# A change to a kernel

A Trainium2 kernel in Tile. Each change is traced through the code before it is run; then its result is given, and at the end why.

## The inputs

From the reference program:

~~~python
D_MODEL = 1024
BATCH = 1
SEQ = 512
DEPTH = 2
GRID_W = 64
CTX_LEN = 256
N_ADA = 9
EPS = 1e-6
NEG_INF = -1e30
ROPE_BASE = 10000.0
D_FF = ((8 * D_MODEL // 3 + 127) // 128) * 128
HEAD_DIM = 64
NA_HEADS = 4
NA_WIN_ROWS = 8
NA_WIN_COLS = 16
NA_QBLOCK_COLS = 16
NA_KBLOCK_COLS = 32
D_A = NA_HEADS * HEAD_DIM
GM_GROUPS = 4
GM_WIDTH = 64
GM_CHUNK = 128
D_B = GM_GROUPS * GM_WIDTH
DA_HEADS = 4
DA_QK_DIM = 64
DA_V_DIM = 2 * DA_QK_DIM
DA_QBLOCK = 128
D_C = DA_HEADS * DA_V_DIM
D_QK_C = DA_HEADS * 2 * DA_QK_DIM
D_MIX = D_A + D_B + D_C
SPLIT_SIZES = (D_A, D_A, D_A, D_B, D_B, D_QK_C, D_QK_C, D_C)
SPLIT_POINTS = (D_A, 2 * D_A, 3 * D_A, 3 * D_A + D_B, 3 * D_A + 2 * D_B,
                3 * D_A + 2 * D_B + D_QK_C, 3 * D_A + 2 * D_B + 2 * D_QK_C)
D_IN = 3 * D_A + 2 * D_B + 2 * D_QK_C + D_C
kernel_name = "hybrid_natten_gmlp_diffattn_dit_block"
_first_inputs = setup_inputs
_narrow_inputs = setup_inputs
~~~

The reference program's inputs, by name, type and shape:

~~~text
x: float32 [1, 512, 1024]
c: float32 [1, 1024]
ctx: float32 [1, 256, 1024]
c_ctx: float32 [1024]
w_ada: float32 [2, 1024, 9216]
b_ada: float32 [2, 9216]
ffn1_w1: float32 [2, 1024, 2816]
ffn1_w3: float32 [2, 1024, 2816]
ffn1_w2: float32 [2, 2816, 1024]
w_in: float32 [2, 1024, 2816]
w_out: float32 [2, 1024, 1024]
na_rpb: float32 [2, 4, 15, 31]
gm_ws: float32 [2, 4, 128, 128]
gm_bs: float32 [2, 4, 128]
gm_norm: float32 [2, 4, 64]
da_lq1: float32 [2, 64]
da_lk1: float32 [2, 64]
da_lq2: float32 [2, 64]
da_lk2: float32 [2, 64]
da_subln: float32 [2, 128]
ffn2_w1: float32 [2, 1024, 2816]
ffn2_w3: float32 [2, 1024, 2816]
ffn2_w2: float32 [2, 2816, 1024]
final_norm: float32 [1024]
~~~

## The kernel

This version passes the check below. Parts that the changes do not touch are left out, as marked.

~~~python
import math
from contextlib import ExitStack
import numpy as np
import concourse.bass as bass
import concourse.tile as tile
from concourse import mybir
from concourse._compat import with_exitstack
from concourse.masks import make_identity
F32 = mybir.dt.float32
F32R = mybir.dt.float32r
AF = mybir.ActivationFunctionType
ALU = mybir.AluOpType
AX = mybir.AxisListType
PSUM = bass.MemoryType.PSUM
DRAM = bass.MemoryType.DRAM
P = 128
D = 1024
NK = D // P
DFF = 2816
NF = DFF // P
LAT = 512
CTX = 256
TOK = LAT + CTX
DEPTH = 2
NH = 4
GRID = 64
EPS = 1e-6
NEG = -1e30
UB = 6
UW = UB * P
AW = 512
NADA = 9 * NK
LEAD = 2 * NK
OFF = {"qa": 0, "ka": 256, "va": 512, "ub": 768, "vb": 1024, "qd": 1280, "kd": 1792, "vd": 2304}
KC0 = [min(max(16 * j - 8, 0), GRID - 32) for j in range(4)]
CL = (0, LAT, 0)
CC = (LAT, CTX, 1)
CLA = (0, 256, 0)
CLB = (256, 256, 0)
GROUPS = [[0, 1]] + [list(range(a, a + 4)) for a in range(2, NF, 4)]
def ffn_steps():
    seq = [("up2", [0, 1])]
    nxt = 2
    for g in GROUPS:
        while nxt <= min(g[-1] + 1, NF - 1):
            seq.append(("up", [nxt]))
            nxt += 1
        seq.append(("down", g))
    return seq
def att_blocks(l):
    c0 = {n: o // P for n, o in OFF.items()}
    seq = []
    for k in range(NK):
        seq += [("win", l, 0, k, c0["va"]), ("win", l, 0, k, c0["va"] + 1)]
        seq += [("win", l, 0, k, c0["qa"]), ("win", l, 0, k, c0["ka"])]
    def nat(name, i):
        return [("win", l, 0, k, c0[name] + 2 * i + j) for k in range(NK) for j in range(2)]
    def col(name, i):
        return [("win", l, 0, k, c0[name] + i) for k in range(NK)]
    seq += nat("vb", 0) + col("ub", 0) + col("ub", 1) + col("qa", 1) + col("ka", 1)
    for h in range(NH):
        if h % 2 == 0:
            seq += nat("vd", h // 2)
        seq += col("kd", h) + col("qd", h)
    for part in (range(0, 4), range(4, NK)):
        for d in range(NK):
            seq += [("wout", l, 0, k, d) for k in part]
    return seq
def stream_order():
    order = []
    for l in range(DEPTH):
        for which in (1, 2):
            for kind, ffs in ffn_steps():
                if kind == "up2":
                    for k in range(NK):
                        for ff in ffs:
                            order += [("w1", l, which, k, ff), ("w3", l, which, k, ff)]
                elif kind == "up":
                    for w in ("w1", "w3"):
                        order += [(w, l, which, k, ffs[0]) for k in range(NK)]
                else:
                    for d in range(NK):
                        order += [("w2", l, which, ff, d) for ff in ffs]
# ... lines 84 to 86 left out
ORDER = stream_order()
POS = {b: i for i, b in enumerate(ORDER)}
NU = -(-len(ORDER) // UB)
class Weights:
    def __init__(self, nc, big, rawp, src):
        self.nc, self.big, self.rawp, self.src = nc, big, rawp, src
        self.raw, self.tiles = {}, {}
        self.dma_at = self.conv_at = self.cur = 0
        self.ahead_by = 4
    def _dma(self, u):
        while self.dma_at <= min(u, NU - 1):
            t = self.rawp.tile([P, UW], F32, name="wraw", tag="raw")
            self.nc.sync.dma_start(out=t, in_=self.src[self.dma_at])
            self.raw[self.dma_at] = t
            self.dma_at += 1
    def _conv(self, u):
        nc = self.nc
        while self.conv_at <= min(u, NU - 1):
            self._dma(self.conv_at + 2)
            raw = self.raw.pop(self.conv_at)
            t = self.big.tile([P, 2, UW], F32R, name="w", tag="T6")
            nc.scalar.activation(t[:, 0], raw, AF.Copy)
            nc.gpsimd.tensor_tensor(t[:, 1], raw, t[:, 0].bitcast(F32), ALU.subtract)
            self.tiles[self.conv_at] = t
            self.conv_at += 1
    def ahead(self, limit=None):
        if self.conv_at <= self.cur + (self.ahead_by if limit is None else limit):
            self._conv(self.conv_at)
    def get(self, key, n=1):
        i = POS[key]
        u, o = divmod(i, UB)
        self.cur = max(self.cur, u)
        self._conv(u)
        t = self.tiles[u]
        return t[:, 0, o * P : (o + n) * P], t[:, 1, o * P : (o + n) * P]
@with_exitstack
def trunk(ctx: ExitStack, tc, a, out):
    nc = tc.nc
    big = ctx.enter_context(tc.tile_pool(name="big", bufs=27))
    rawp = ctx.enter_context(tc.tile_pool(name="rawp", bufs=5))
    tmpp = ctx.enter_context(tc.tile_pool(name="tmpp", bufs=6))
    accp = ctx.enter_context(tc.tile_pool(name="accp", bufs=2))
    cst = ctx.enter_context(tc.tile_pool(name="cst", bufs=1))
    sml = ctx.enter_context(tc.tile_pool(name="sml", bufs=4))
    psA = ctx.enter_context(tc.tile_pool(name="psA", bufs=2, space=PSUM))
    psB = ctx.enter_context(tc.tile_pool(name="psB", bufs=4, space=PSUM))
    drp = ctx.enter_context(tc.tile_pool(name="drp", bufs=1, space=DRAM))
    ctx.enter_context(tc.manual_schedule())
    def t6(shape, dt, name):
        return big.tile(shape, dt, name=name, tag="T6")
    def tmp(n, name="tmp"):
        return tmpp.tile([P, n], F32, name=name, tag="tmp")
    def bank(shape=(P, 512), name="bk"):
        return psB.tile(list(shape), F32, name=name, tag="B")
    def banks(name="bks"):
        return psA.tile([P, 2, 512], F32, name=name, tag="A")
    def small(n, name):
        return sml.tile([P, n], F32, name=name, tag=name)
    def f(ap):
        return ap.bitcast(F32)
    def touch(func):
        nc.scalar.activation(spare, ones[:, 0:1], func)
    def split(hi, lo, src, scale=None):
        if scale is None:
            nc.scalar.activation(hi, src, AF.Copy)
            nc.vector.tensor_tensor(lo, src, f(hi), ALU.subtract)
        else:
            nc.scalar.activation(hi, src, AF.Copy, scale=scale)
            nc.vector.scalar_tensor_tensor(lo, src, scale, f(hi), ALU.mult, ALU.subtract)
    def mm3(o, s, m, first, last):
        nc.tensor.matmul(o, s[0], m[0], start=first, stop=False)
        nc.tensor.matmul(o, s[0], m[1], start=False, stop=False)
        nc.tensor.matmul(o, s[1], m[0], start=False, stop=last)
    def pair(t, cols, rows=slice(None)):
        return t[rows, 0, cols], t[rows, 1, cols]
    ident = cst.tile([P, P], F32, name="ident")
    make_identity(nc, ident)
    ones = cst.tile([P, P], F32, name="ones")
    nc.vector.memset(ones, 1.0)
    spare = cst.tile([P, 1], F32, name="spare")
    mhalf = cst.tile([P, 24], F32, name="mhalf")
    nc.vector.memset(mhalf, -0.5)
    cT = cst.tile([P, NK, 2], F32, name="cT")
    cpad = tmp(NK * 32, "cpad").rearrange("p (k w) -> p k w", w=32)
    nc.vector.memset(cpad, 0.0)
    sel = cst.tile([P, 2], F32, name="sel")
    nc.vector.tensor_reduce(sel, ident.rearrange("p (j w) -> p w j", w=32)[:, 0:2], AX.X, ALU.add)
    cB = cst.tile([P, 2, 2, AW], F32, name="cB")
    part = cst.tile([P, NK, 4], F32, name="part")
    bada = cst.tile([P, DEPTH, 72], F32, name="bada")
    modT = [cst.tile([P, 72, 2], F32, name=f"modT{l}") for l in range(DEPTH)]
    s1 = [cst.tile([P, 3, NK, 2], F32, name=f"s1_{l}") for l in range(DEPTH)]
    gt = [cst.tile([P, 3, NK, 2], F32, name=f"gt_{l}") for l in range(DEPTH)]
    fin = cst.tile([P, NK], F32, name="fin")
    subg = cst.tile([P, DEPTH], F32, name="subg")
    lam = cst.tile([P, DEPTH], F32, name="lam")
    nc.sync.dma_start(out=cT, in_=a["cT"])
    nc.sync.dma_start(out=bada, in_=a["badaT"])
    class Ada:
        def __init__(self):
            self.units = [(l, n) for l in range(DEPTH) for n in range(NADA)][LEAD:]
            self.at = self.dma_at = 0
            self.raw = {}
            self.done = {(0, m) for m in range(2)}
        def fetch(self, u):
            while self.dma_at <= min(u, len(self.units) - 1):
                l, n = self.units[self.dma_at]
                t = t6([P, 3, AW], F32, "araw")
                nc.sync.dma_start(out=t[:, 0:2], in_=a["wadaT"][l, n])
                self.raw[self.dma_at] = t
                self.dma_at += 1
        def unit(self):
            if self.at >= len(self.units):
                return
            l, n = self.units[self.at]
            self.fetch(self.at)
            raw = self.raw.pop(self.at)
            self.at += 1
            for v in range(2):
                for h in range(2):
                    nc.vector.tensor_tensor_reduce(
                        out=raw[:, 2],
                        in0=raw[:, h],
                        in1=cB[:, v, h],
                        op0=ALU.mult,
                        op1=ALU.add,
                        scale=1.0,
                        scalar=0.0,
                        accum_out=part[:, n % NK, 2 * v + h : 2 * v + h + 1],
                    )
            if n % NK == NK - 1:
                m = n // NK
                sums = small(2 * NK, "asum")
                halves = part.rearrange("p c (v h) -> p c v h", h=2)
                s2 = sums.rearrange("p (c v) -> p c v", v=2)
                nc.vector.tensor_tensor(s2, halves[:, :, :, 0], halves[:, :, :, 1], ALU.add)
                self.store(l, NK * m, NK, sums)
                self.done.add((l, m))
        def store(self, l, c0, n, src):
            nc.vector.tensor_tensor(
                modT[l][:, c0 : c0 + n, :],
                src.rearrange("p (c v) -> p c v", v=2),
                bada[:, l, c0 : c0 + n, None].to_broadcast([P, n, 2]),
                ALU.add,
            )
        def need(self, l, m):
            while (l, m) not in self.done:
                self.unit()
            self.derive(l, m, 0, NK)
        def derive(self, l, m, k0, n):
            src = modT[l][:, 8 * m + k0 : 8 * m + k0 + n, :]
            if m % 3 == 1:
                nc.vector.tensor_scalar(s1[l][:, m // 3, k0 : k0 + n], src, 1.0, None, ALU.add)
            elif m % 3 == 2:
                nc.vector.tensor_scalar(gt[l][:, m // 3, k0 : k0 + n], src, 1.0 if m == 5 else 0.5, None, ALU.mult)
    ada = Ada()
    W = Weights(nc, big, rawp, a["wst"])
    X = [None] * 4
    def xs(d, ch):
        return X[d // 2][:, d % 2, ch[0] : ch[0] + ch[1]]
    class Norm:
        def __init__(self, ch):
            self.ch = ch
            self.acc = accp.tile([P, ch[1]], F32, name="acc", tag="acc")
            self.n, self.sq = 0, None
        def add(self, src):
            n = self.ch[1]
            if self.n == 0:
                nc.scalar.activation(self.acc, src, AF.Square)
            else:
                sq = tmp(n, "sq")
                nc.scalar.activation(sq, src, AF.Square)
                self.push()
                self.sq = sq
            self.n += 1
        def push(self):
            if self.sq is not None:
                nc.vector.tensor_tensor(self.acc, self.acc, self.sq, ALU.add)
                self.sq = None
        def root(self, count):
            self.push()
            nt = self.ch[1] // P
            self.bc = ps = bank(name="bc")
            for t in range(nt):
                nc.tensor.matmul(ps[:, t : t + 1], self.acc[:, t * P : (t + 1) * P], ones[:, 0:1], start=True, stop=True)
            self.rs = rstd(ps[:, 0:nt], nt, count)
        def spread(self):
            spread(self.rs, self.ch[1] // P, self.bc)
    def rstd(src, n, count):
        ms = small(24, "ms")
        nc.vector.tensor_scalar(ms[:, 0:n], src, 1.0 / count, EPS, ALU.mult, ALU.add)
        rs = small(24, "rs")
        nc.gpsimd.tensor_tensor(rs[:, 0:n], ms[:, 0:n], mhalf[:, 0:n], ALU.pow)
        return rs
    def diag(rs, n, c0=0):
        dg = tmp(512, "dg")
        nc.vector.tensor_tensor(
            dg[:, 0 : n * P].rearrange("p (t q) -> p t q", q=P),
            ident[:, None, :].to_broadcast([P, n, P]),
            rs[:, c0 : c0 + n, None].to_broadcast([P, n, P]),
            ALU.mult,
        )
        return dg
    def spread(rs, n, ps):
        dg = diag(rs, n)
        nc.tensor.matmul(ps[:, 0 : n * P], ones, dg[:, 0 : n * P], start=True, stop=True)
        return ps
    def norm_gen(nm, xn, l, sub, run=NK):
        c0, n, v = nm.ch
        nm.root(D)
        yield
        nm.spread()
        yield
        sh = [modT[l][:, 24 * sub + k, v : v + 1] for k in range(NK)]
        last = None
        def low(k, val):
            hi, lo = pair(xn[k], slice(c0, c0 + n))
            nc.vector.scalar_tensor_tensor(lo, val, sh[k], f(hi), ALU.add, ALU.subtract)
        for k in range(NK):
            val = tmp(n, "val")
            nc.vector.scalar_tensor_tensor(val, xs(k, nm.ch), s1[l][:, sub, k, v : v + 1], nm.bc[:, 0:n], ALU.mult, ALU.mult)
            nc.scalar.activation(xn[k][:, 0, c0 : c0 + n], val, AF.Identity, bias=sh[k])
            if last is not None:
                low(*last)
                yield
            last = (k, val)
            if k % run == run - 1:
                low(*last)
                last = None
                yield
    def drain(g):
        for _ in g:
            pass
    class Prep:
        def __init__(self, chs, l=None, sub=None):
            self.chs, self.l, self.sub = chs, l, sub
            if l is not None:
                ada.need(l, 3 * sub)
                ada.need(l, 3 * sub + 1)
                self.xn = new_xn()
            self.gens = []
        def start(self, nm):
            nm.push()
            self.gens.append(norm_gen(nm, self.xn, self.l, self.sub))
        def tick(self, seg, step):
            for c, g in enumerate(self.gens):
                n = 0
                if len(self.chs) > 2:
                    n = step in (1, 6) if seg == c + 1 else seg == c + 2
                elif c == 0:
                    n = (0, 1, 0, 0, 1, 1, 1, 1)[step] if seg == 1 else 2
                elif seg == 2:
                    n = (0, 0, 0, 1, 0, 1, 4, 4)[step]
                for _ in range(n):
                    next(g, None)
        def finish(self, c):
            drain(self.gens[c])
    PACE, PACE0 = (0, 1, 1), (2, 1, 1)
    def up_tail(ps1, ps3, n, g, c0):
        s = tmp(n, "silu")
        nc.scalar.activation(s, ps1, AF.Silu)
        nc.vector.tensor_tensor(s, s, ps3, ALU.mult)
        hi, lo = pair(g, slice(c0, c0 + n))
        split(hi, lo, s)
    def up2_gen(l, which, ffs, ch, xn, G):
        c0, n, v = ch
        ps = [banks("up") for _ in ffs]
        touch(AF.Silu)
        for k in range(NK):
            for i, ff in enumerate(ffs):
                for w in range(2):
# ... lines 358 to 369 left out
    def up_gen(l, which, ff, ch, xn, G):
        c0, n, v = ch
        if n > 256:
            ps = banks("up")
        else:
            ps = bank((P, 2, 256), "upc")
        for w in range(2):
            for k in range(NK):
                mm3(
                    ps[:, w, 0:n],
                    W.get((("w1", "w3")[w], l, which, k, ff)),
                    pair(xn[k], slice(c0, c0 + n)),
                    k == 0,
                    k == NK - 1,
                )
                if k % 4 == 3:
                    W.ahead()
                    if w and k == NK - 1:
                        up_tail(ps[:, 0, 0:n], ps[:, 1, 0:n], n, G[ff], c0)
                    yield
    def gate_add(ps, l, sub, d, ch):
        x = xs(d, ch)
        nc.vector.scalar_tensor_tensor(x, ps, gt[l][:, sub, d, ch[2] : ch[2] + 1], x, ALU.mult, ALU.add)
    def down_gen(l, which, ffs, ch, G, nm):
        c0, n, v = ch
        sub = 0 if which == 1 else 2
        for d in range(NK):
            ps = bank(name="dn")
            for i, ff in enumerate(ffs):
                mm3(
                    ps[:, 0:n],
                    W.get(("w2", l, which, ff, d)),
                    pair(G[ff], slice(c0, c0 + n)),
                    i == 0,
                    i == len(ffs) - 1,
                )
            W.ahead()
            gate_add(ps[:, 0:n], l, sub, d, ch)
            if nm is not None:
                nm.add(xs(d, ch))
            yield
    def new_xn():
        return [t6([P, 2, TOK], F32R, "xn") for _ in range(NK)]
    def ffn(l, which, whole, prep, after, per, late=None):
        sub = 0 if which == 1 else 2
        G = {}
        W.ahead_by = 4
        xn, chs = prep.xn, prep.chs
        hooks = NF - 2 + len(GROUPS) - 1
        stop = min(ada.at + (4 if late else 0) + per[0] + (per[1] + per[2]) * hooks, len(ada.units))
        def more(n):
            for _ in range(n):
                if ada.at < stop:
                    ada.unit()
            ada.fetch(min(ada.at + 1, stop - 1))
        for kind, ffs in ffn_steps():
            if kind == "up2":
                for ff in ffs:
                    G[ff] = t6([P, 2, TOK], F32R, "g")
                for c, ch in enumerate(chs):
                    seg = len(chs) + c
                    if c == 0 or late is not None:
                        for step, _ in enumerate(up2_gen(l, which, ffs, ch, xn, G)):
                            if step < NK:
                                prep.tick(seg, step)
                            if c and step % 2:
                                more(1)
                        if c == 0 and late is not None:
                            G[2] = t6([P, 2, TOK], F32R, "g")
                            for step, _ in enumerate(up_gen(l, which, 2, ch, xn, G)):
                                prep.tick(0, step)
                    else:
                        prep.finish(c)
                        for i, ff in enumerate(ffs):
                            for step, _ in enumerate(up_gen(l, which, ff, ch, xn, G)):
                                prep.tick(seg, 4 * i + step)
                if late is not None:
                    late()
                more(per[0])
            elif kind == "up":
                begun = ffs[0] in G
                if not begun:
                    G[ffs[0]] = t6([P, 2, TOK], F32R, "g")
                for ch in whole[1:] if begun else whole:
                    drain(up_gen(l, which, ffs[0], ch, xn, G))
                    more(per[1 if ch is CL else 2])
            elif ffs[-1] < NF - 1:
                if ffs[0] == 0:
                    ada.need(l, 3 * sub + 2)
                for ch in whole:
                    drain(down_gen(l, which, ffs, ch, G, None))
                    more(per[1 if ch is CL else 2])
                for ff in ffs:
                    del G[ff]
            else:
                xn.clear()
                nxt = after()
                for c, ch in enumerate(nxt.chs):
                    nm = Norm(ch)
                    for step, _ in enumerate(down_gen(l, which, ffs, ch, G, nm)):
                        nxt.tick(c, step)
                    nxt.start(nm)
                return nxt
    class Filler:
        def __init__(self):
            self.queue, self.timed, self.done = [], [], set()
            self.cur = None
            self.credit, self.ratio = 0.0, 1.0
        def add(self, tag, gen):
            self.queue.append((tag, gen))
        def step(self):
            for t in list(self.timed):
                t[0] -= 1
# ... lines 483 to 485 left out
            if self.cur is None:
                if not self.queue:
                    return None
                self.cur = self.queue.pop(0)
            cost = next(self.cur[1], None)
            if cost is None:
                self.done.add(self.cur[0])
# ... lines 493 to 495 left out
        def until(self, tag):
            while tag not in self.done:
                self.step()
        def spend(self, cost):
            self.credit += cost * self.ratio
            while self.credit > 0:
                c = self.step()
                if c is None:
                    return
                self.credit -= c
        def later(self, n, fn):
            self.timed.append([n, fn])
        def finish(self):
            while self.step() is not None or self.timed:
                pass
    def attention(l, prep, after):
        xn = prep.xn
        both = l < DEPTH - 1
        W.ahead_by = 2
        lam_init = 0.8 - 0.6 * math.exp(-0.3 * l)
        xsave = drp.tile([4, P, 2, TOK], F32, name=f"xsave{l}")
        msave = drp.tile([4, P, 2, TOK], F32, name=f"msave{l}")
        vsave = drp.tile([LAT, 2, 256], F32, name=f"vsave{l}")
        qch = [CL, CC] if both else [CL]
        ncol = TOK if both else LAT
        F = Filler()
        def save(tile_, i):
            nc.sync.dma_start(out=msave[i, :, :, 0:ncol], in_=f(tile_[:, :, 0:ncol]))
        def cols(ch):
            return slice(ch[0], ch[0] + ch[1])
        def wkey(name, k, i=0):
            return ("win", l, 0, k, OFF[name] // P + i)
        def nat_mm(ps, tt, k, name, i):
            mm3(ps, pair(xn[k], slice(tt * P, (tt + 1) * P)), W.get(wkey(name, k, 2 * i), 2), k == 0, k == NK - 1)
        def col_mm(ps, ch, k, name, i):
            mm3(ps[:, 0 : ch[1]], W.get(wkey(name, k, i)), pair(xn[k], cols(ch)), k == 0, k == NK - 1)
        def nat_gen(name, i, tts, use):
            for tt in tts:
                ps = bank(name="nat")
                for k in range(NK):
                    nat_mm(ps[:, 0:256], tt, k, name, i)
                    if k == 4:
                        W.ahead()
                use(tt, ps[:, 0:256])
                yield 2620
        def col_gen(name, i, chs, use):
            for ch in chs:
                ps = bank(name="tp")
                for k in range(NK):
                    col_mm(ps, ch, k, name, i)
                    if k % 4 == 3:
                        W.ahead()
                        if ch is CL and k == 3:
                            yield 2590
                use(ch, ps[:, 0 : ch[1]])
                yield 2600
        stage = [t6([P, 2, 2, 256], F32R, "vst") for _ in range(2)]
        vac = t6([P, 2, 2, 256], F32R, "vac")
        qa, ka = {}, {}
        mixa, mixb, mixc = {}, {}, {}
        def va_use(tt, ps):
            dst = stage[tt // 2][:, tt % 2] if tt < 4 else vac[:, tt - 4]
            split(dst[:, 0], dst[:, 1], ps)
        def qk_use(t, scale):
            def use(ch, ps):
                c0, n, v = ch
                hi, lo = pair(t, cols(ch))
                if scale is not None and v == 0:
                    q = tmp(n, "qj")
                    r = n // GRID
                    nc.scalar.activation(
# ... lines 567 to 577 left out
        def qk_na(i):
            qa[i], ka[i] = t6([P, 2, TOK], F32R, "qa"), t6([P, 2, TOK], F32R, "ka")
            return qk_use(qa[i], 0.125), qk_use(ka[i], None)
        use_q, use_k = qk_na(0)
        for c, ch in enumerate(prep.chs):
# ... lines 583 to 623 left out
        class NaUnit:
            def __init__(self, th, j, ctxq):
                self.th, self.j, self.ctxq, self.o = th, j, ctxq, None
                self.cost = 1700 if ctxq else 3500
            def prefetch(self):
                if not self.ctxq:
                    self.bias = rawp.tile([P, 3, 256], F32, name="nbias", tag="raw")
                    nc.sync.dma_start(out=self.bias, in_=a["nab"][l, self.th, self.j])
# ... lines 632 to 674 left out
            def s0b(self):
                n = 256 if self.ctxq else 512
                rs = small(2, "nrs")
                nc.vector.reciprocal(rs, self.ss)
                for h in range(2):
                    nc.vector.tensor_scalar(self.p[h][:, 0:n], self.p[h][:, 0:n], rs[:, h : h + 1], None, ALU.mult)
            def s1(self):
                nk = 2 if self.ctxq else 4
                self.pt = [t6([P, 4, 256], F32R, "npt") for _ in range(2)]
                for k0 in range(0, nk, 2):
                    ps = bank((P, 2, 256), "nat")
                    for i in range(2):
                        for h in range(2):
                            nc.tensor.transpose(
                                ps[:, i, h * P : (h + 1) * P], self.p[h][:, (k0 + i) * P : (k0 + i + 1) * P], ident
                            )
                    split(self.pt[0][:, k0 : k0 + 2], self.pt[1][:, k0 : k0 + 2], ps)
                self.p = None
# ... lines 693 to 734 left out
        def vb_use(tt, ps):
            nc.scalar.activation(gv[:, tt], ps, AF.Gelu)
            sq = tmp(256, "gsq")
            nc.scalar.activation(sq, gv[:, tt], AF.Square)
            nc.vector.tensor_reduce(sums[:, 4 * tt : 4 * tt + 4], sq.rearrange("p (g w) -> p g w", w=64), AX.X, ALU.add)
        def ub_use(i):
            def use(ch, ps):
                nc.scalar.activation(gu[:, i, cols(ch)], ps, AF.Gelu)
            return use
        def qk1_gen():
            uq, uk = qk_na(1)
            yield from col_gen("qa", 1, qch, uq)
            yield from col_gen("ka", 1, [CL, CC], uk)
# ... lines 748 to 753 left out
        def load_windows():
            src = vsave.rearrange("(h r c) e d -> h r c (e d)", h=2, c=GRID)
            for j in range(4):
                for half in range(2):
                    i = 2 * j + half
                    for r in range(4):
                        nc.sync.dma_start(
                            out=f(vaw[i // 3][32 * r : 32 * r + 32, i % 3]).rearrange("p e d -> p (e d)"),
                            in_=src[half, r, KC0[j] : KC0[j] + 32],
                        )
        load_windows()
        rs = rstd(sums[:, 0 : 4 * nt], 4 * nt, 64)
# ... lines 766 to 806 left out
        def vd_gen(i):
            vd[i] = [t6([P, 3, 2, 256], F32R, "vd") for _ in range(2)]
            def use(tt, ps):
                dst = vd[i][tt // 3][:, tt % 3]
                split(dst[:, 0], dst[:, 1], ps)
            yield from nat_gen("vd", i, range(6), use)
# ... lines 813 to 826 left out
                def turn():
                    nc.gpsimd.tensor_tensor(sw, sw, rope[:, 1], ALU.mult)
                    nc.vector.tensor_tensor(r, r, rope[:, 0], ALU.mult)
                def add():
                    nc.vector.tensor_tensor(r, r, sw, ALU.add)
                    nc.scalar.activation(hi, r, AF.Copy)
                def low():
                    nc.vector.tensor_tensor(lo, r, f(hi), ALU.subtract)
                    store[h] = t
                    F.done.add(f"{name}{h}")
# ... lines 837 to 845 left out
        def shared_bank(name, of):
            box = {}
            def get(j):
                if of(j) not in box:
                    box[of(j)] = bank((P, 2, 256), name)
                return box[of(j)]
            return get
        units = []
# ... lines 854 to 862 left out
        first.o, units[0] = units[0].o, first
        pts, craw = {}, {}
        class DiffUnit:
            def __init__(self, h, qt, last):
                self.h, self.qt, self.last, self.ctxq = h, qt, last, qt >= 4
                self.n = 256 if self.ctxq else TOK
                self.cost = 1900 if self.ctxq else 3600
            def prefetch(self):
                pass
            def s0(self):
# ... lines 873 to 877 left out
                rows = [slice(0, 64), slice(64, 128)]
                self.e = t6([P, 2, TOK], F32, "e")
                self.ss = small(2, "dss")
                nmx = small(2, "dmx")
                parts = ((0, 0, 0), (0, 1, 1), (1, 0, 2))
                if self.ctxq:
                    ps = banks("sc")
                    for x, y, z in parts:
                        for c in range(2):
                            nc.tensor.matmul(
                                ps[:, c, 0:256], q[rows[c], x, qc], k[rows[c], y, LAT:TOK], start=z == 0, stop=z == 2
                            )
                    nc.vector.tensor_reduce(nmx, ps[:, :, 0:256], AX.X, ALU.max, negate=True)
                    for c in range(2):
                        nc.scalar.activation(
# ... lines 893 to 896 left out
                for x, y, z in parts:
                    for ks in (slice(0, LAT), slice(LAT, TOK)):
                        for c in range(2):
                            nc.tensor.matmul(pss[c][:, ks], q[rows[c], x, qc], k[rows[c], y, ks], start=z == 0, stop=z == 2)
                for c in range(2):
                    nc.vector.tensor_reduce(nmx[:, c : c + 1], pss[c][:, 0:TOK], AX.X, ALU.max, negate=True)
                    nc.scalar.activation(
                        self.e[:, c], pss[c][:, 0:TOK], AF.Exp, bias=nmx[:, c : c + 1], accum_out=self.ss[:, c : c + 1]
                    )
            def s0b(self):
                n = self.n
                rs = small(2, "drs")
                nc.vector.reciprocal(rs, self.ss)
                e0, e1 = self.e[:, 0, 0:n], self.e[:, 1, 0:n]
                nc.vector.tensor_scalar(e1, e1, rs[:, 1:2], lam[:, l : l + 1], ALU.mult, ALU.mult)
                nc.vector.scalar_tensor_tensor(e0, e0, rs[:, 0:1], e1, ALU.mult, ALU.subtract)
            def s1(self):
                key = (self.h, self.qt // 2)
                if key not in pts:
                    pts[key] = [t6([P, 6, 256], F32R, "pt") for _ in range(2)]
                hi, lo = pts[key]
                q0 = (self.qt % 2) * P
                nkt = self.n // P
                for k0 in range(0, nkt, 3):
                    m = min(3, nkt - k0)
                    ps = bank(name="dt")
                    for i in range(m):
                        nc.tensor.transpose(
                            ps[:, i * P : (i + 1) * P], self.e[:, 0, (k0 + i) * P : (k0 + i + 1) * P], ident
                        )
# ... lines 927 to 929 left out
            def s2(self):
# ... lines 931 to 936 left out
                for i, tt in enumerate(kts):
                    v = [vd[h // 2][tt // 3][:, tt % 3, e, (h % 2) * P : (h % 2) * P + P] for e in range(2)]
                    mm3(o[:, 0:256], v, (hi[:, i], lo[:, i]), i == 0, i == len(kts) - 1)
                c0 = (self.qt - 1) * P
                nc.scalar.activation(craw[h][:, c0 : c0 + 256], o[:, 0:256], AF.Copy)
                if self.last:
                    qd.pop(h)
                    kd.pop(h)
                    if h % 2:
                        vd.pop(h // 2)
                    tails.append(sub_norm(h))
        class Lazy(dict):
            def __missing__(self, i):
                self[i] = t6([P, 2, TOK], F32, "craw")
                return self[i]
        crt = Lazy()
        for h in range(NH):
            qts = ([4, 5] if both else []) + list(range(4))
            units += [DiffUnit(h, qt, qt == qts[-1]) for qt in qts]
        def sub_norm(h):
            src = craw.pop(h)
            m = t6([P, 2, TOK], F32R, "mixc")
            parts = [(0, 4)] + ([(4, 2)] if both else [])
            sqs = []
            for t0, n in parts:
                sqs.append(tmp(512, "ssq"))
                nc.scalar.activation(sqs[-1][:, 0 : n * P], src[:, t0 * P : (t0 + n) * P], AF.Square)
            yield
            st = bank(name="sst")
            for (t0, n), sq in zip(parts, sqs):
                for t in range(n):
                    nc.tensor.matmul(st[:, t0 + t : t0 + t + 1], sq[:, t * P : (t + 1) * P], ones[:, 0:1], start=True, stop=True)
            del sqs, sq
            nn = 6 if both else 4
            rs = rstd(st[:, 0:nn], nn, P)
            yield
            for t0, n in parts:
                dg = diag(rs, n, t0)
                yield
                bc = bank(name="sbc")
                nc.tensor.matmul(bc[:, 0 : n * P], ones, dg[:, 0 : n * P], start=True, stop=True)
                c = slice(t0 * P, (t0 + n) * P)
                val = tmp(512, "sval")
                nc.vector.scalar_tensor_tensor(
                    val[:, 0 : n * P], src[:, c], subg[:, l : l + 1], bc[:, 0 : n * P], ALU.mult, ALU.mult
                )
                nc.scalar.activation(m[:, 0, c], val[:, 0 : n * P], AF.Copy)
                yield
                nc.vector.tensor_tensor(m[:, 1, c], val[:, 0 : n * P], f(m[:, 0, c]), ALU.subtract)
                del val, dg
            if h % 2:
                del crt[h // 2]
            mixc[h] = m
        mixes = [None] * NK
        def reload_mixes():
            for i, k in ((0, 2), (1, 3), (2, 0), (3, 1)):
                mixes[k] = t6([P, 2, TOK], F32R, "mix")
                nc.sync.dma_start(out=f(mixes[k][:, :, 0:ncol]), in_=msave[i, :, :, 0:ncol])
            yield 0.0
        def reload_x():
            for k in range(NK):
                xn[k] = None
            for d2 in range(4):
                X[d2] = t6([P, 2, TOK], F32, "x")
                nc.sync.dma_start(out=X[d2], in_=xsave[d2])
            ada.need(l, 5)
            yield 5000.0
        def out_tile(d, ch, part):
            c0, n, v = ch
            ps = bank(name="op")
            for i, k in enumerate(part):
                mm3(ps[:, 0:n], W.get(("wout", l, 0, k, d)), pair(mixes[k], slice(c0, c0 + n)), i == 0, i == len(part) - 1)
            W.ahead()
            gate_add(ps[:, 0:n], l, 1, d, ch)
        def out_gen():
            for d in range(NK):
                for ch in qch:
                    out_tile(d, ch, range(0, 4))
                    yield 2600 if ch is CL else 1310
        F.queue.insert(len(F.queue) - 1, ("mixes", reload_mixes()))
        F.add("x", reload_x())
        F.add("outa", out_gen())
        tails = []
        N = len(units)
        fill = 104000.0 + (21000.0 if both else 0.0)
        F.ratio = 0.86 * fill / sum(u.cost for u in units)
        F.credit = 0.0
        for i in range(N + 2):
            if i + 1 < N:
                units[i + 1].prefetch()
            if i < N:
                units[i].s0()
            cost = units[min(i, N - 1)].cost
            F.spend(cost / 2)
            if 0 <= i - 2:
                units[i - 2].s2()
            F.spend(cost / 2)
            if i < N:
                units[i].s0b()
            if 0 <= i - 1 < N:
                units[i - 1].s1()
            for t in list(tails):
                if next(t, t) is t:
                    tails.remove(t)
        del vaw, vac
        while tails:
            F.step()
            for t in list(tails):
                if next(t, t) is t:
                    tails.remove(t)
        F.finish()
        del rope
        for h in range(NH):
            mixes[4 + h] = mixc[h]
        nxt = after()
        for c, ch in enumerate(nxt.chs):
            nm = Norm(ch)
            for d in range(NK):
                out_tile(d, ch, range(4, NK))
                nm.add(xs(d, ch))
                nxt.tick(c, d)
            nxt.start(nm)
        return nxt
    nc.scalar.activation(cT, cT, AF.Silu)
    nc.vector.tensor_copy(cpad[:, :, 0:2], cT)
    for d2 in range(4):
        X[d2] = t6([P, 2, TOK], F32, "x")
        nc.sync.dma_start(out=X[d2][:, :, 0:LAT], in_=a["xT"][:, 2 * d2 : 2 * d2 + 2, 0:LAT])
    first, rows, lv = {}, {}, []
    def fetch_first(c):
        first[c] = [t6([P, 2, AW], F32, "ada0") for _ in range(4)]
        for i, t in enumerate(first[c]):
            nc.sync.dma_start(out=t, in_=a["wada"][c, 2 * i : 2 * i + 2].rearrange("k p n -> p k n"))
    def first_ada(c):
        ps = bank(name="ada0ps")
        for k in range(NK):
            j = k % 4
            nc.tensor.matmul(
                ps[32 * j : 32 * j + 32],
                cpad[:, k, :],
                first[c][k // 2][:, k % 2],
                start=k < 4,
                stop=k >= 4,
                tile_position=(0, 32 * j),
            )
        del first[c]
        row = tmp(AW, "adarow")
        nc.scalar.activation(row, ps, AF.Copy)
        rows[c] = row
    def first_map(c):
        row = rows.pop(c)
        ps = bank(name="ada0t")
        for i in range(4):
            nc.tensor.matmul(ps[:, 2 * i : 2 * i + 2], row[:, i * P : (i + 1) * P], sel, start=True, stop=True)
        for m in range(2):
            ada.store(0, 8 * m + 2 * c, 2, ps[:, 4 * m : 4 * m + 4])
        ada.derive(0, 1, 2 * c, 2)
    for c in range(3):
        fetch_first(c)
        W._dma(c)
    nL, nC = Norm(CL), Norm(CC)
    for d in range(NK):
        nL.add(xs(d, CL))
    nL.push()
    xn = new_xn()
    gL, gC = norm_gen(nL, xn, 0, 0, 2), norm_gen(nC, xn, 0, 0)
    def begin():
        next(gL)
        next(gL)
        first_ada(0)
        W.ahead()
        fetch_first(3)
        W._dma(3)
        for d2 in range(4):
            nc.sync.dma_start(out=X[d2][:, :, LAT:TOK], in_=a["xT"][:, 2 * d2 : 2 * d2 + 2, LAT:TOK])
        W._dma(4)
        nc.sync.dma_start(out=cB, in_=a["cB"])
        for l in range(DEPTH):
            lv.append(tmp(256, "lv"))
            nc.sync.dma_start(out=lv[l], in_=a["lamv"][l])
        nc.sync.dma_start(out=fin, in_=a["finT"])
        nc.sync.dma_start(out=subg, in_=a["subg"])
        first_map(0)
        next(gL)
        next(gL)
        first_ada(1)
        yield
        for c in range(1, 4):
            first_map(c)
            next(gL)
            next(gL)
            yield
            if c < 3:
                first_ada(c + 1)
                yield
        for d in range(0, NK, 4):
            for e in range(d, d + 4):
                nC.add(xs(e, CC))
            yield
        nC.push()
        nc.scalar.activation(cB, cB, AF.Silu)
        yield
        yield from gC
    class First(Prep):
        def __init__(self):
            super().__init__([CL, CC])
            self.xn = xn
            self.g = begin()
            next(self.g)
        def tick(self, seg, step):
            for _ in range((1, 0, 1, 4)[step] if seg == 0 else 1):
                next(self.g, None)
        def finish(self, c):
            drain(self.g)
    def lambdas():
        for l in range(DEPTH):
            init = 0.8 - 0.6 * math.exp(-0.3 * l)
            dots = small(2, "dots")
            for i in range(2):
                pr = tmp(64, "lpr")
                nc.vector.tensor_tensor(
                    pr, lv[l][:, 128 * i : 128 * i + 64], lv[l][:, 128 * i + 64 : 128 * i + 128], ALU.mult
                )
                nc.vector.tensor_reduce(dots[:, i : i + 1], pr, AX.X, ALU.add)
            nc.scalar.activation(dots, dots, AF.Exp)
            nc.vector.scalar_tensor_tensor(lam[:, l : l + 1], dots[:, 0:1], init, dots[:, 1:2], ALU.add, ALU.subtract)
            nc.vector.tensor_scalar(subg[:, l : l + 1], subg[:, l : l + 1], 1.0 - init, None, ALU.mult)
        lv.clear()
    class Last(Prep):
        def start(self, nm):
            nm.push()
            self.gens.append(self.tail(nm))
        def tail(self, nm):
            c0, n, v = nm.ch
            nm.root(D)
            yield
            nm.spread()
            yield
            for d in range(NK):
                o = tmp(n, "o")
                nc.vector.scalar_tensor_tensor(o, xs(d, nm.ch), fin[:, d : d + 1], nm.bc[:, 0:n], ALU.mult, ALU.mult)
                nc.sync.dma_start(out=out[d * P : (d + 1) * P, c0 : c0 + n], in_=o)
                yield
    full, thirds, halves = [CL, CC], [CLA, CLB, CC], [CLA, CLB]
    prep = First()
    for l in range(DEPTH):
        last = l == DEPTH - 1
        prep = ffn(l, 1, full, prep, lambda: Prep(thirds, l, 1), *((PACE,) if l else (PACE0, lambdas)))
        prep = attention(l, prep, lambda: Prep(halves if last else thirds, l, 2))
        if last:
            prep = ffn(l, 2, [CL], prep, lambda: Last(halves), (0, 0, 0))
            for c in range(2):
                prep.finish(c)
        else:
            prep = ffn(l, 2, full, prep, lambda: Prep(thirds, l + 1, 0), PACE)
def _pack(i):
    f32 = np.float32
# ... lines 1194 to 1202 left out
    tokens = np.concatenate([i["x"][0], i["ctx"][0]], 0)
    xT = tokens.T.reshape(NK, P, TOK).transpose(1, 0, 2)
    cT = np.stack([i["c"][0], i["c_ctx"]], -1).reshape(NK, P, 2).transpose(1, 0, 2)
    lead = np.concatenate([np.r_[256 * c : 256 * c + 256, D + 256 * c : D + 256 * c + 256] for c in range(4)])
    wada = i["w_ada"][0][:, lead].reshape(NK, P, 4, AW).transpose(2, 0, 1, 3)
    wadaT = i["w_ada"].transpose(0, 2, 1).reshape(DEPTH, NADA, P, 2, AW)
    cB = np.broadcast_to(np.stack([i["c"][0], i["c_ctx"]]).reshape(1, 2, 2, AW), (P, 2, 2, AW))
    rows, kh = LAT // GRID, 8
    nab = np.zeros((DEPTH, 2, 4, P, 3, kh * 32), f32)
    r = np.arange(rows)
    dr = np.arange(kh)[None, :] - r[:, None] + 7
    for j in range(4):
# ... lines 1215 to 1220 left out
        b = np.where(inw[None, None, None, :, None, :], b, f32(NEG))
        nab[:, :, j, :, 0:2] = b.reshape(DEPTH, 2, 2, P, kh * 32).transpose(0, 1, 3, 2, 4)
    t = np.arange(LAT)
    fr = (f32(10000.0) ** (-np.arange(16, dtype=f32) / f32(16))).astype(f32)
    ang = np.concatenate([(t // GRID).astype(f32)[:, None] * fr, (t % GRID).astype(f32)[:, None] * fr], -1)
    cos, sin = np.cos(ang).T, np.sin(ang).T
    rope = np.stack([np.tile(cos, (4, 1)), np.concatenate([-sin, sin, -sin, sin], 0)], 1).astype(f32)
    gmn = np.broadcast_to(i["gm_norm"].reshape(DEPTH, 1, 256), (DEPTH, P, 256))
    wsT = i["gm_ws"].transpose(0, 3, 1, 2).reshape(DEPTH, P, 4 * P)
    bsb = np.repeat(i["gm_bs"].reshape(DEPTH, 2, 2, P), 64, axis=2).transpose(0, 2, 1, 3).reshape(DEPTH, P, 2 * P)
    lamv = np.concatenate([i["da_lq1"], i["da_lk1"], i["da_lq2"], i["da_lk2"]], -1)
    lamv = np.broadcast_to(lamv[:, None, :], (DEPTH, P, 256))
    return {
        "wst": wst.reshape(NU, P, UW),
# ... lines 1235 to 1238 left out
        "cB": cB,
        "badaT": i["b_ada"].reshape(DEPTH, 72, P).transpose(2, 0, 1),
        "nab": nab,
        "rope": rope,
# ... lines 1243 to 1249 left out
def kernel(**inputs):
# ... lines 1251 to 1254 left out
    aps = {
        k: nc.dram_tensor(f"in_{k}_dram", v.shape, mybir.dt.from_np(v.dtype), kind="ExternalInput").ap()
        for k, v in arrays.items()
    }
    out = nc.dram_tensor("out_dram", (D, LAT), F32, kind="ExternalOutput").ap()
    with tile.TileContext(nc) as tc:
        trunk(tc, aps, out)
    r = _run(nc, [{f"in_{k}_dram": v for k, v in arrays.items()}], core_ids=[0])
# ... lines 1263 to 1265 left out
~~~

## The check

Each version is built for the chip and then run in the instruction-level simulator with its race detector on. The run must end, and the outputs must be finite and agree with the reference within bounds. A version can fail by a data race, a semaphore race, a deadlock, NaN or inf, wrong values, a read of memory that it has not written, or a refusal by the build. The simulator fills memory that was never written with NaN and refuses most reads of bytes that still belong to an earlier tile. Tile gives a tile its slot at its first write; tiles of one tag take their slots in the order in which the code first writes them, while other ready work may be reordered; a deadlock over slots is found when the kernel is built.

## Change 1, to the kernel above

~~~diff
--- before.py
+++ after.py
@@ -270,8 +270,12 @@
             for t in range(nt):
                 nc.tensor.matmul(ps[:, t : t + 1], self.acc[:, t * P : (t + 1) * P], ones[:, 0:1], start=True, stop=True)
             self.rs = rstd(ps[:, 0:nt], nt, count)
+        def diag(self):
+            self.dg = diag(self.rs, self.ch[1] // P)
         def spread(self):
-            spread(self.rs, self.ch[1] // P, self.bc)
+            n = self.ch[1]
+            nc.tensor.matmul(self.bc[:, 0:n], ones, self.dg[:, 0:n], start=True, stop=True)
+            self.dg = None
     def rstd(src, n, count):
         ms = small(24, "ms")
         nc.vector.tensor_scalar(ms[:, 0:n], src, 1.0 / count, EPS, ALU.mult, ALU.add)
@@ -287,13 +291,11 @@
             ALU.mult,
         )
         return dg
-    def spread(rs, n, ps):
-        dg = diag(rs, n)
-        nc.tensor.matmul(ps[:, 0 : n * P], ones, dg[:, 0 : n * P], start=True, stop=True)
-        return ps
     def norm_gen(nm, xn, l, sub, run=NK):
         c0, n, v = nm.ch
         nm.root(D)
+        yield
+        nm.diag()
         yield
         nm.spread()
         yield
@@ -332,11 +334,11 @@
             for c, g in enumerate(self.gens):
                 n = 0
                 if len(self.chs) > 2:
-                    n = step in (1, 6) if seg == c + 1 else seg == c + 2
+                    n = step in (1, 4, 6) if seg == c + 1 else seg == c + 2
                 elif c == 0:
-                    n = (0, 1, 0, 0, 1, 1, 1, 1)[step] if seg == 1 else 2
+                    n = (0, 1, 0, 1, 1, 1, 1, 1)[step] if seg == 1 else 2
                 elif seg == 2:
-                    n = (0, 0, 0, 1, 0, 1, 4, 4)[step]
+                    n = (0, 0, 0, 1, 1, 1, 4, 4)[step]
                 for _ in range(n):
                     next(g, None)
         def finish(self, c):
@@ -416,7 +418,7 @@
         W.ahead_by = 4
         xn, chs = prep.xn, prep.chs
         hooks = NF - 2 + len(GROUPS) - 1
-        stop = min(ada.at + (4 if late else 0) + per[0] + (per[1] + per[2]) * hooks, len(ada.units))
+        stop = min(ada.at + (6 if late else 0) + per[0] + (per[1] + per[2]) * hooks, len(ada.units))
         def more(n):
             for _ in range(n):
                 if ada.at < stop:
@@ -435,16 +437,21 @@
                             if c and step % 2:
                                 more(1)
                         if c == 0 and late is not None:
+                            W.ahead_by = 1
                             G[2] = t6([P, 2, TOK], F32R, "g")
                             for step, _ in enumerate(up_gen(l, which, 2, ch, xn, G)):
                                 prep.tick(0, step)
+                                if step % 2 == 0:
+                                    more(1)
                     else:
                         prep.finish(c)
                         for i, ff in enumerate(ffs):
                             for step, _ in enumerate(up_gen(l, which, ff, ch, xn, G)):
                                 prep.tick(seg, 4 * i + step)
+                prep.finish(len(chs) - 1)
                 if late is not None:
                     late()
+                    W.ahead_by = 4
                 more(per[0])
             elif kind == "up":
                 begun = ffs[0] in G
@@ -1103,6 +1110,7 @@
     def begin():
         next(gL)
         next(gL)
+        next(gL)
         first_ada(0)
         W.ahead()
         fetch_first(3)
@@ -1111,8 +1119,9 @@
             nc.sync.dma_start(out=X[d2][:, :, LAT:TOK], in_=a["xT"][:, 2 * d2 : 2 * d2 + 2, LAT:TOK])
         W._dma(4)
         nc.sync.dma_start(out=cB, in_=a["cB"])
+        both_lv = rawp.tile([P, DEPTH, 256], F32, name="lv", tag="raw")
         for l in range(DEPTH):
-            lv.append(tmp(256, "lv"))
+            lv.append(both_lv[:, l])
             nc.sync.dma_start(out=lv[l], in_=a["lamv"][l])
         nc.sync.dma_start(out=fin, in_=a["finT"])
         nc.sync.dma_start(out=subg, in_=a["subg"])
@@ -1144,7 +1153,7 @@
             self.g = begin()
             next(self.g)
         def tick(self, seg, step):
-            for _ in range((1, 0, 1, 4)[step] if seg == 0 else 1):
+            for _ in range((1, 1, 1, 4)[step] if seg == 0 else 1):
                 next(self.g, None)
         def finish(self, c):
             drain(self.g)
@@ -1169,6 +1178,8 @@
         def tail(self, nm):
             c0, n, v = nm.ch
             nm.root(D)
+            yield
+            nm.diag()
             yield
             nm.spread()
             yield
~~~

### Trace

1. Hunks in order.
   - `Norm`: `diag()` writes a `tmp` tile into `self.dg`. `spread()` becomes one matmul into `self.bc` (tag B).
   - The free function `spread` is removed, and `norm_gen` gains a yield around `nm.diag()`.
   - `Prep.tick`: three tables change.
   - `ffn` `stop`: 4 becomes 6 (ada units, T6 `araw` tiles).
   - `ffn` late path: `W.ahead_by = 1`, two `more(1)` calls, and `ahead_by` back to 4; outside it, a `prep.finish(len(chs) - 1)`.
   - `begin`: a third `next(gL)`. `lv` moves from two `tmp` tiles to one `raw` tile.
   - `First.tick`: (1,0,1,4) becomes (1,1,1,4).
   - `Last.tail`: an extra `diag` yield.

2. Names. Does `diag(self.rs, ...)` inside the method call itself? Class scope is not visible inside a method body, so the name is the enclosing function's `diag(rs, n, c0=0)`. It returns a [P,512] tile, and `self.dg[:, 0:n]` with n = 512 or 256 covers just what it wrote (nt*128). `ones` and `dg` are F32 in SBUF and the output is one bank, as before. `sub_norm` calls `diag` directly. Lines 766 to 806 are left out, so a call of the old `spread` there cannot be excluded by reading.

3. `begin` by hand. The yields of `norm_gen` are now root, diag, spread, then 8 in the k loop (k=0 gives none alone; with run=2 each pair gives two). The three `next(gL)` reach spread. After `first_map(0)` two more give val 0, val 1, low 0, low 1. `first_map(0)` stores columns 0 and 1 of m=0 and m=1 and derives `s1` for them, so each pair has its `modT` before it is read. Without the third `next` the pairs would lag; with it they match.

4. `First.tick` totals. After the `next` in `__init__`, the remaining yields are 5 (maps and adas), 2 (nC adds), 1 (silu of cB), then 11 of `gC`: 19.
   - Segment 2: 8 ticks. Tick 1 writes k=2,3, tick 3 writes k=4,5, tick 5 writes k=6,7, tick 8 is the cB silu. The matmul of step 2 follows tick 2, that of step 4 follows tick 4, that of step 6 follows tick 6. Each `xn[k]` is written first.
   - Segment 0: tick 9 root, 10 diag, 11 spread, 12 to 15 give low 0 to 3.
   - Segment 3 (CC): step 0 reads k=0, which is ready; ticks 16 to 19 give low 4 to 7 after steps 0 to 3. The matmul of step 4 comes after tick 19.
   The inner lines of `up2_gen` are left out; its loop header `for k in range(NK)` and the caller's `step < NK` support one step per k.

5. `Prep.tick`, three chunks: steps 1, 4, 6 of segment c+1 are root, diag, spread; the 8 ticks of segment c+2 end the k loop. That is 11 of 11. Two chunks, c=0: segment 1 gives 1+1+1 and three k ticks, the same three k ticks as before. At segment 2 `xn[0..2]` are complete and two more lows follow each step, always ahead of step k. c=1: 1+1+1+4+4 = 11. `Last` has root, diag, spread and 8 outputs, drained by `finish`.

6. The added `prep.finish(len(chs) - 1)`: `Prep.finish` drains `gens[c]`, already drained or exhausted; an exhausted generator does nothing. `First.finish` ignores c. No reordering arises.

7. `more(1)` in `up_gen(.., 2, ..)`: does `unit()` read `cB` before its Silu? The Silu is tick 8, at the end of segment 2; the first `more(1)` is in segment 0. In program order it is later, and the dependency on the same tile is tracked. `stop` gains 2 for the 2 added calls. Calls in all: 2 + 4 + 2 + 39 + 10 = 57 against stop 6 + 2 + 2*25 = 58; before, 55 against 56. The one prefetched leftover is unchanged.

8. T6 slots (27) there, the tightest place. X 4, `xn` 8, G 3 make 15. Units 0 to 7 of the stream (48 blocks of w1/w3 for ff 0, 1, 2) are read again for CC, so they stay live. In the CL pass `cur` reaches 31//6 = 5, and `ahead_by` 4 lets conversion reach unit 9 at most: 10 tiles, 25 in all. `araw`: `fetch(at)`, use, then `fetch(at+1)` leaves two live: 27. The third is written after the used one's last read. Does `W.ahead` add one? With `ahead_by = 1`, `cur` 7 permits `conv_at` <= 8, while conv_at may be 10: none is added. If conversion was slower, it stops at unit 8. At most 27 of 27. The `ada0` tiles were freed by `first_ada(3)` at tick 4. After CC, units 0 to 4 are free before `ahead_by = 4` returns. The limit `ahead_by = 1` is what closes this.

9. `raw` slots (5). Units 0 to 4 are fetched, and `W.ahead()` in `begin` converts unit 0 before. `both_lv` is the sixth tile and takes unit 0's slot once conversion 0 has read it. Conversion 0 depends on the row copy of `first_ada(0)` in ScalarE's order, whose DMAs were all issued earlier on the sync queue, so no cycle. Size: 512 floats against 768, so no growth. `lv` then stays until `lambdas`, leaving four slots. `_conv(c)` fetches c+2, needing raws c, c+1, c+2: three. Would a strict rotation make unit 9 wait for `lv`? The pool hands out any free slot: in T6 the X tiles outlive many cycles of weight tiles under the same tag in the passing kernel, which rotation could not do.

10. `lv` contents: `both_lv[:, l]` is [P,256], filled by `a["lamv"][l]` of [P,256]; `lambdas` reads columns 0 to 255. Both halves are written first, and `lv.clear()` comes after the reads.

11. `tmp` slots (6). `dg` now lives from diag to spread. For three chunks, steps 4 to 6: dg 1, the other generator's `last` plus a new val 2, Norm's held square 1, with another square only outside that moment: at most 4. In `up_gen`, `silu` falls at steps 3 and 7, outside this window. Adding `cpad` and a leftover val, even if held, gives 6. Two `lv` tiles have left this pool.

12. PSUM. `bc` is still taken in `root`, read by `rstd`, overwritten by the spread matmul, then read by DVE. That is start=True, stop=True, which clears the bits and overwrites the data as the Trainium skill's page "PSUM — Partial Sum Buffer" states for a group's first matmul. The root to spread window is the same (steps 1 to 6) or shorter (1 to 4), so tag B holds no more banks.

13. Forecast. No read precedes its write and every tick total matches its yields. The riskiest new access is the early `araw` fetch with T6 full at 27, closed by `W.ahead_by = 1`; next is `both_lv` in `raw`, closed by three raws needed out of four. The remaining doubt is the hidden lines of `up2_gen` and 583 to 623. The version is expected to pass.

Verdict before the run: it passes the check (chance of passing: 86 in 100).

### Result

The version deadlocked.

~~~text
DeadlockException: Deadlock detected!
Tile w_8257 (needed by I-8258, InstActivation from kernel.py::108) is waiting for a slot of tag 'T6' of pool 'big' (bufs=27); all of that tag's slots are held by araw_4570, craw_7100, e_8190, kd_7771, kd_8039, mix_8215, mix_8217, mix_8219, mix_8221, mixc_7642, pt_8177, pt_8178, qd_7948, rope_6148, vd_7373, vd_7374, w_7998, w_8055, w_8240, xn_4631, xn_4632, xn_4633, xn_4634, xn_4635, xn_4636, xn_4637, xn_4638.
If the tiles on a line above must be live at the same time, raise bufs= for their tag or give some of them another tag.
  line 1271, in kernel: with tile.TileContext(nc) as tc:
~~~

## Trying a fix

Tile `w_8257` finds all 27 T6 slots held, one by `araw_4570`, older than attention's `xn_4631`: an ada row fetched in the first `ffn` and not consumed. Before the change, `more` asked for 4 + 2 + 39 + 10 = 55 units; only 7 preceded the first `down`, so `ada.need(l, 2)` ran an eighth itself: 56, equal to `stop`. The two new calls make 57 and put 9 units before that `down`, so `need` runs none. Yet `6 if late` sets `stop` to 58, and the last `ada.fetch` loads unit 57, which stays through attention. Step 7 missed `need`'s unit, so its "unchanged" leftover is new. The repair matches the bound to 57 units; 5 does so and keeps both new calls. No other `ffn` call passes `late`; the next one's 50 calls match its bound.

~~~diff
--- before.py
+++ after.py
@@ -419,5 +419,5 @@
         xn, chs = prep.xn, prep.chs
         hooks = NF - 2 + len(GROUPS) - 1
-        stop = min(ada.at + (6 if late else 0) + per[0] + (per[1] + per[2]) * hooks, len(ada.units))
+        stop = min(ada.at + (5 if late else 0) + per[0] + (per[1] + per[2]) * hooks, len(ada.units))
         def more(n):
             for _ in range(n):
~~~

With `stop` at 57, the last `more` leaves `ada.at` at 57 and fetches nothing further, so attention starts without an `araw` tile and `w_8257` gets the freed slot. The following `ffn` runs from 57 to 107, and the next is capped at 128, again without a leftover. The count of four calls in `up2_gen` rests partly on left-out lines. A later fault over `tmp` or T6 could still have been hidden, but the known shortage is one slot. Chance of passing: 86 in 100.

The patched version passed the check.

The run confirms that a bound of 57 ends the deadlock; the patched version was not run on a chip. The patch cures the fault and gives up one row prefetched across attention. "the last `ada.fetch` loads unit 57" is wrong: the fetch after the 56th unit already does. The 4 rests on left-out lines of `up2_gen`. Reloading some `mix` tiles after `xn[k] = None` is another place.

## Why change 1 failed

Tile finds a deadlock over slots when the kernel is built: a tile whose last reader lies in a later phase keeps its slot through every phase between, and a new tile of the same tag cannot be given it. The passing kernel was protected because the modulation demanded early supplied the one unit that the `more` calls lacked, so no row crossed into attention.

On a chip. The build stops while the instructions are being ordered, so no program exists and nothing reaches a chip.

The trace in hindsight. Step 7 went wrong. It counted only `more` calls and assumed that nothing else runs `unit()`. The printed `need` does: `while (l, m) not in self.done: self.unit()`. With `LEAD = 2 * NK`, the queue starts at modulation 2, which was where the hidden unit could be found.

Step 8 then named the first `ffn`'s opening `up2` stage "the tightest place" and summed T6 only there. Attention was never visited, though `reload_mixes` writes four `mix` tiles while all eight `xn` are still live; `xn[k] = None` comes later, in `reload_x`. Step 13's risk, an early `araw` with T6 full, was the right kind of tile in the wrong phase. The limit `W.ahead_by = 1` has no bearing on it: the patched version passes with that line as it was. Step 12's "or shorter (1 to 4)" is also wrong, though without effect: the old table `(0, 1, 0, 0, 1, 1, 1, 1)` already put root at step 1 and spread at step 4, so that window is unchanged.

To carry over. When a change adds calls that consume prefetched units against a fixed stop, count every consumer, demand-driven ones such as `need` included, on both sides of the change. Then carry any unconsumed tile into the later phases that share its tag.
